# A change to a kernel

A Trainium2 kernel in Tile. Each change is traced through the code before it is run; then its result is given, and at the end why.

## The inputs

From the reference program:

~~~python
D_MODEL = 1024
BATCH = 1
SEQ = 512
DEPTH = 2
DEC_BATCH = 1
DEC_SEQ = 32
PAST_LEN = 256
CHUNK = 64
N_EVEN = (DEPTH + 1) // 2
N_ODD = DEPTH // 2
PLE_DIM = 256
RMS_EPS = 1e-6
A_WIDTH = 512
A_CONV = 3
B_WIDTH = 512
S5_GROUP = 16
S5_GROUPS = B_WIDTH // S5_GROUP
S5_STATE = 64
S5_BLOCK = 128
C_HEADS = 8
C_HEAD_DIM = 64
C_WIDTH = C_HEADS * C_HEAD_DIM
Q_BLOCK = 128
D_HEADS = 8
D_WIDTH = 512
D_HEAD_DIM = D_WIDTH // D_HEADS
GMLP_CHUNK = 128
D_FF = 2816
FFN_CONV = 3
EVEN_IN = 3 * A_WIDTH + B_WIDTH
ODD_IN = 3 * C_WIDTH + C_HEADS + 2 * D_WIDTH
MASK_VALUE = -1e30
kernel_name = "hybrid_streaming_encoder_step"
_first_inputs = setup_inputs
_narrow_inputs = setup_inputs
~~~

The reference program's inputs, by name, type and shape:

~~~text
x_prompt: float32 [1, 512, 1024]
x_sample: float32 [1, 32, 1024]
p_prompt: float32 [2, 1, 512, 256]
p_sample: float32 [2, 1, 32, 256]
cache_conv_a: float32 [1, 1, 2, 512]
state_ssm_re: float32 [1, 1, 32, 64]
state_ssm_im: float32 [1, 1, 32, 64]
cache_k: float32 [1, 1, 256, 8, 64]
cache_v: float32 [1, 1, 256, 8, 64]
cache_logf: float32 [1, 1, 256, 8]
cache_ffn_conv: float32 [2, 1, 2, 5632]
g_mix_pre: float32 [2, 1024]
g_mix_post: float32 [2, 1024]
g_ffn_pre: float32 [2, 1024]
g_ffn_post: float32 [2, 1024]
w_even_in: float32 [1, 1024, 2048]
w_conv_a: float32 [1, 3, 512]
s5_a_re: float32 [1, 32, 64]
s5_a_im: float32 [1, 32, 64]
s5_log_dt: float32 [1, 32]
s5_b_re: float32 [1, 32, 64, 16]
s5_b_im: float32 [1, 32, 64, 16]
s5_c_re: float32 [1, 32, 16, 64]
s5_c_im: float32 [1, 32, 16, 64]
s5_d: float32 [1, 32, 16]
w_glu: float32 [1, 512, 512]
w_even_out: float32 [1, 1024, 1024]
w_odd_in: float32 [1, 1024, 2568]
b_forget: float32 [1, 8]
w_spatial: float32 [1, 8, 128, 128]
b_spatial: float32 [1, 8, 128]
g_gmlp_v: float32 [1, 512]
w_odd_out: float32 [1, 1024, 1024]
w_ffn_up: float32 [2, 1024, 5632]
w_ffn_conv: float32 [2, 3, 5632]
w_ffn_down: float32 [2, 2816, 1024]
w_ple: float32 [2, 256, 1024]
w_ple_gate: float32 [2, 1024, 1024]
~~~

## The kernel

This version passes the check below. Parts that the changes do not touch are left out, as marked.

~~~python
from contextlib import ExitStack
import numpy as np
import concourse.bass as bass
import concourse.tile as tile
from concourse import mybir
from concourse._compat import with_exitstack
F32 = mybir.dt.float32
F32R = mybir.dt.float32r
I32 = mybir.dt.int32
AF = mybir.ActivationFunctionType
OP = mybir.AluOpType
PSUM = bass.MemoryType.PSUM
# ... lines 13 to 20 stand in the diff
FF_PARTS = ((0, 8), (8, 16), (16, 22))
M = 137
SS0 = 129
MAGIC = 12582912.0
LOG2E = 1.4426950408889634
EPS = 1e-6
NEG = -1e30
PC = {}
def _pc(name, n):
    PC[name] = (PC["_n"], n)
    PC["_n"] += n
PC["_n"] = 0
for _n, _w in (("g_mix_pre", 16), ("g_mix_post", 16), ("g_ffn_pre", 16), ("g_ffn_post", 16),
               ("conv_a", 12), ("hist_a", 8), ("conv_f", 264), ("a_re", 16), ("a_im", 16),
# ... lines 35 to 37 left out
NPRM = PC["_n"]
# ... lines 39 to 43 left out
    for layer in range(2):
# ... lines 45 to 55 left out
def trunk_kernel(ctx: ExitStack, tc: tile.TileContext, A: dict, dbg=None):
    nc = tc.nc
    vec, act, pool_e, pe = nc.vector, nc.scalar, nc.gpsimd, nc.tensor
    const = ctx.enter_context(tc.tile_pool(name="const", bufs=1))
    main = ctx.enter_context(tc.tile_pool(name="main", bufs=1))
    small = ctx.enter_context(tc.tile_pool(name="small", bufs=2))
    mm = ctx.enter_context(tc.tile_pool(name="mm", bufs=4, space=PSUM))
    ulist = units()
    loaded = []
    wmain = ctx.enter_context(tc.tile_pool(name="wmain", bufs=4))
# ... lines 66 to 68 left out
    def prefetch(i):
        while len(loaded) <= min(i, wsc["end"] + 3, len(ulist) - 1):
# ... lines 71 to 76 left out
            raw = rp.tile([128, 8, 128], F32, tag="raw", name="raw", bufs=rb)
            nc.sync.dma_start(raw[:, :K], A[name][idx])
            wh = wp.tile([128, 8, 128], F32R, tag="wh", name="wh", bufs=4)
# ... lines 80 to 84 left out
    def ps_tile():
        psc["n"] += 1
        p_ = psc["extra"] if psc["extra"] is not None and psc["n"] % 7 % 2 else mm
        return p_.tile([128, 512], F32, tag="mm", name="ps")
# ... lines 89 to 93 left out
    def mm_job(ps, u, ks, xh, xl, c0, n, k0=0):
        wh, wl = loaded[u]
# ... lines 96 to 102 left out
    waiting = set()
    def task(gen, *tags):
        waiting.update(tags)
        tasks.append(gen)
# ... lines 107 to 124 left out
    def phase(n, K, src, consume, delta=4, after=(None, None), each=None, halves=(0, 1), rate=2,
              lag=1, ks=None):
        us = take(n)
        if len(halves) == 1:
            seq = [(halves[0], i) for i in range(n)]
        else:
            seq = []
            for i in range(n + delta):
                if i < n:
                    seq.append((0, i))
                if i >= delta:
                    seq.append((1, i - delta))
        pend = []
        def drain():
            half, i, ps = pend.pop(0)
            need(("r", half))
            consume(half, i, ps[:, :HALVES[half][1]])
            if i == n - 1 and after[half] is not None:
                after[half]()
        for m_, (half, i) in enumerate(seq):
            if each is not None:
                each(m_)
            prefetch(us[i])
            need(("x", half))
            c0, w = HALVES[half]
            ps = ps_tile()
            xh, xl, off = src(half)
            mm_job(ps, us[i], ks or range(K), xh, xl, off, w)
            if half == halves[-1]:
                prefetch(us[i] + wsc["ring"])
            elif m_ < delta:
                prefetch(us[0] + wsc["ring"] - 1)
            pend.append((half, i, ps))
            run(rate)
            while len(pend) > lag:
                drain()
        while pend:
            drain()
    prm = const.tile([128, NPRM], F32, tag="prm", name="prm")
    nc.sync.dma_start(prm, A["prm"])
    cst = const.tile([128, NCST], F32, tag="cst", name="cst")
    ident = cst[:, 0:128]
# ... lines 167 to 171 left out
    zero = const.tile([128, 8], F32, tag="zero", name="zero")
    vec.memset(zero, 0.0)
    warm = mm.tile([128, 512], F32, tag="mm", name="warm")
    for _ in range(9):
        pe.matmul(warm[:, 0:256], zero[:, 0:1].to_broadcast([128, 128]), zero[:, 0:1].to_broadcast([128, 256]),
                  start=True, stop=True)
    act.activation(mhalf, zero[:, 0:4], AF.Gelu_apprx_tanh)
    vec.memset(mhalf, -0.5)
    def P(name, j=0, n=1):
        o, _ = PC[name]
        return prm[:, o + j:o + j + n]
    hca = const.tile([128, NUP, 2], F32, tag="hca", name="hca")
    hcs = const.tile([128, 2, NUP, 2], F32, tag="hcs", name="hcs")
    fout = const.tile([128, 2, NUP, 4], F32, tag="fout", name="fout")
    Xh = main.tile([128, 8, T], F32R, tag="xh", name="Xh")
    Xl = main.tile([128, 8, T], F32R, tag="xl", name="Xl")
    def new_h():
# ... lines 189 to 194 stand in the diff
        def add(self, src, scale=None):
            w = HALVES[self.half][1]
            first = self.ss is None
            t = small.tile([128, T - 256], F32, tag="ss%d" % self.half if first else "sq", name="sq",
# ... lines 199 to 204 left out
        def fin(self, nfeat, out=None, ps=None):
# ... lines 206 to 215 left out
            pool_e.tensor_tensor(rc[:, :nb], mc[:, :nb], mhalf[:, :nb], op=OP.pow)
# ... lines 217 to 219 left out
            rB = out if out is not None else small.tile([128, T - 256], F32, tag="rB%d" % self.half,
# ... lines 221 to 223 left out
    def split_x(k, c0, n, src, g=None):
        xh_, xl_ = Xh[:, k, c0:c0 + n], Xl[:, k, c0:c0 + n]
        act.activation(xh_, src, AF.Copy, scale=1.0 if g is None else g)
# ... lines 227 to 230 left out
    def residual(half, h, y, st, gpost, gnext, rB=None):
        c0, w = HALVES[half]
# ... lines 233 to 236 left out
        for k in range(8):
            yk, hk = y[:, k], h[:, k, c0:c0 + w]
            vec.scalar_tensor_tensor(yk, yk, P(gpost[0], gpost[1] * 8 + k), r, op0=OP.mult, op1=OP.mult)
            vec.tensor_tensor(hk, hk, yk, op=OP.add)
            split_x(k, c0, w, hk, None if gnext is None else P(gnext[0], gnext[1] * 8 + k))
            yield
        waiting.discard(("x", half))
        if rB is not None:
            for k in range(8):
                s2.add(h[:, k, c0:c0 + w])
                if k % 2:
                    yield k == 7
            rB[half] = yield from s2.fin(D)
        waiting.discard(("r", half))
    def out_proj(layer, h, y, rB, halves, rate=4, ks=None):
        st = [Stat(0), Stat(1)]
        def c_out(half, j, ps):
            act.activation(y[half][:, j], ps, AF.Copy)
            st[half].add(y[half][:, j])
        def a_out(half):
            def f():
# ... lines 258 to 264 stand in the diff
        wscope(8 + 2 * NG + 24 + 11, fs.enter_context(tc.tile_pool(name="wf%d" % layer, bufs=4)))
        psc["extra"] = fs.enter_context(tc.tile_pool(name="fp%d" % layer, bufs=3, space=PSUM))
        psc["st"] = fs.enter_context(tc.tile_pool(name="fs%d" % layer, bufs=1, space=PSUM))
        def new_y():
            return [ff.tile([128, 8, w], F32, tag="y%d" % i, name="y", bufs=1)
                    for i, (_, w) in enumerate(HALVES)]
        rB = [None, None]
        prefetch(ucur[0] + 2)
        if h is None:
            h = new_h()
            for c0, w in HALVES:
                nc.sync.dma_start(h[:, :, c0:c0 + w], A["x"][:, :, c0:c0 + w])
        out_proj(layer, h, new_y(), rB, (0, 1))
        y = new_y()
        if dbg is not None and "h_mix%d" % layer in dbg:
            nc.sync.dma_start(dbg["h_mix%d" % layer], h)
        ps_r = ff.tile([128, 2, T - SEQ], F32, tag="psr", name="psr", bufs=1)
        nc.sync.dma_start(ps_r, A["ps"][layer])
        cg = [{}, {}]
        def conv_w(tap, ct):
            return P("conv_f", (layer * 3 + tap) * NUP + ct)
        st = [Stat(0), Stat(1)]
        for p, (f0, f1) in enumerate(FF_PARTS):
            gt = [[ff.tile([128, 8, w], F32R, tag="g%d%s" % (half, s), name="g%s" % s, bufs=1)
                   for s in "hl"] for half, (_, w) in enumerate(HALVES)]
            def c_up(half, i, ps, f0=f0, gt=gt):
# ... lines 291 to 314 stand in the diff
                else:
                    g = cg[half].pop(f)
                    vec.tensor_tensor(g, g, t, op=OP.mult)
# ... lines 318 to 324 stand in the diff
                    act.activation(yk, ps, AF.Copy)
                else:
                    vec.tensor_tensor(yk, yk, ps, op=OP.add)
                if p == len(FF_PARTS) - 1:
                    st[half].add(yk)
            def a_down(half):
                def f():
                    task(residual(half, h, y[half], st[half], ("g_ffn_post", layer), None),
# ... lines 333 to 335 left out
            phase(8, f1 - f0, lambda half, gt=gt: (gt[half][0], gt[half][1], 0), c_down, delta=6, rate=2, lag=4,
                  after=(a_down(0), a_down(1)) if last else (None, None))
        nc.sync.dma_start(A["o_ffn"][:, layer], fout[:, layer])
        if dbg is not None and "h_ffn%d" % layer in dbg:
            nc.sync.dma_start(dbg["h_ffn%d" % layer], h)
# ... lines 341 to 343 left out
        pB = [[ff.tile([128, T - 256], F32R, tag="ct%d" % i, name="pB", bufs=2) for k in range(2)] for i in range(2)]
# ... lines 345 to 350 left out
        for half, (c0, w) in enumerate(HALVES):
# ... lines 352 to 361 left out
        def c_gate(half, j, ps):
            c0, w = HALVES[half]
# ... lines 364 to 380 left out
        def next_x(half):
            c0, w = HALVES[half]
            for k in range(8):
                split_x(k, c0, w, h[:, k, c0:c0 + w], P(next_g[0], next_g[1] * 8 + k))
# ... lines 385 to 387 left out
            res[half] = yield from st[half].fin(D)
            waiting.discard(("r", half))
        phase(8, 8, src_x, c_gate, delta=6, after=(a_gate(0), a_gate(1)), rate=2, lag=1)
# ... lines 391 to 393 left out
        if dbg is not None and "h_out%d" % layer in dbg:
            nc.sync.dma_start(dbg["h_out%d" % layer], h)
        fs.close()
        return h, res
    def mixer_even(h):
        ms = ExitStack()
        s5 = ms.enter_context(tc.tile_pool(name="s5", bufs=1))
        aux = ms.enter_context(tc.tile_pool(name="s5p", bufs=1, space=PSUM))
        Ec = s5.tile([128, 16, M], F32, tag="E", name="Ec", bufs=2)
        Es = s5.tile([128, 16, M], F32, tag="E", name="Es", bufs=2)
# ... lines 404 to 411 stand in the diff
        pool_e.memset(Cm, 0.0)
        def pt(shape, name):
            return s5.tile(shape, F32, tag="pt", name=name, bufs=4)
        rB = [None, None]
        rB2 = [None, None]
        def norm(half):
            c0, w = HALVES[half]
            st = Stat(half)
            for k in range(8):
                split_x(k, c0, w, h[:, k, c0:c0 + w], P("g_mix_pre", k))
# ... lines 422 to 424 left out
            for k in range(0, 8, 2):
                t = pt([128, 2, w], "sq")
                act.activation(t, h[:, k:k + 2, c0:c0 + w], AF.Square)
# ... lines 428 to 432 left out
            st.ss = small.tile([128, T - 256], F32, tag="ss%d" % half, name="ss", bufs=1)
            vec.tensor_tensor(st.ss[:, :w], s2[:, 0], s2[:, 1], op=OP.add)
            rB[half] = yield from st.fin(D, ps=aux.tile([128, 512], F32, tag="y", name="rp", bufs=2))
# ... lines 436 to 439 left out
        task(norm(0), ("x", 0), ("r", 0))
        task(norm(1), ("x", 1), ("r", 1), "h")
# ... lines 442 to 444 left out
        task(free_h())
        UV = {}
        def c_u(half, f, ps):
            if not UV:
# ... lines 449 to 452 left out
                pool_e.memset(UV["UU"][:, :, :, 128:129], 0.0)
            UU = UV["UU"]
            if half == 0:
                vec.tensor_tensor(UU[:, f, :, 0:64].rearrange("p j m -> p m j"),
                                  ps.rearrange("p (m j) -> p m j", j=4),
                                  rB[0].rearrange("p (m j) -> p m j", j=4), op=OP.mult)
            else:
                vec.tensor_tensor(UU[:, f, :, 64:128].rearrange("p j m -> p m j"),
# ... lines 461 to 468 stand in the diff
            nsb[0] += 1
            return sb[:, nsb[0] - 1]
        def tt(a, b, op, out=None):
            o = new() if out is None else out
            vec.tensor_tensor(o, a, b, op=op)
            return o
        def ts(a, s1, op0, s2=None, op1=None, out=None):
            o = new() if out is None else out
# ... lines 477 to 481 left out
        def sv(a, s, b, op0, op1, out=None):
            o = new() if out is None else out
            vec.scalar_tensor_tensor(o, a, s, b, op0=op0, op1=op1)
            return o
        def rnd(x, scale):
            k = ts(x, scale, OP.mult, MAGIC, OP.add)
            return ts(k, MAGIC, OP.subtract, out=k)
        def horner(r, cs):
            a = ts(r, float(cs[-1]), OP.mult)
            for c in cs[-2::-1]:
                sv(a, float(c), r, OP.add, OP.mult, out=a)
            return a
        it = s5.tile([128, 16], I32, tag="it", name="it", bufs=2)
        def expo(x):
            x = ts(x, 88.0, OP.min, -87.0, OP.max)
            k = rnd(x, LOG2E)
            sv(k, -0.693359375, x, OP.mult, OP.add, out=x)
            sv(k, 2.12194440e-4, x, OP.mult, OP.add, out=x)
            a = horner(x, [1.0, 1 / 2, 1 / 6, 1 / 24, 1 / 120, 1 / 720, 1 / 5040, 1 / 40320])
# ... lines 501 to 506 stand in the diff
        vec.memset(seg[:, 0:1], 0.0)
        vec.memset(seg[:, 128:129], 0.0)
        tmp = [new(), new()]
        K_ = {}
        def cmul(o, a, b):
            tt(a[0], b[0], OP.mult, out=tmp[0])
            tt(a[1], b[1], OP.mult, out=tmp[1])
            tt(tmp[0], tmp[1], OP.subtract, out=o[0])
            tt(a[0], b[1], OP.mult, out=tmp[0])
            tt(a[1], b[0], OP.mult, out=tmp[1])
            tt(tmp[0], tmp[1], OP.add, out=o[1])
        def pwi(i):
            return pw[:, i, 0], pw[:, i, 1]
        def discretize():
            nc.sync.dma_start(raw, A["s5_bc"])
            dt = expo(P("log_dt", 0, 16))
            yield
            mag = expo(tt(P("a_re", 0, 16), dt, OP.mult))
            yield
            ph = tt(P("a_im", 0, 16), dt, OP.mult)
            n = rnd(ph, 0.3183098861837907)
            p1 = 3.140625
            p2 = float(np.float32(np.pi - p1).view(np.int32) & ~0xFFF)
            p2 = float(np.int32(p2).view(np.float32))
            p3 = float(np.pi - p1 - p2)
# ... lines 532 to 536 left out
            tt(q, q, OP.mult, out=q)
            sg = ts(q, -2.0, OP.mult, 1.0, OP.add, out=q)
            yield
            r2 = tt(ph, ph, OP.mult)
            fac = [1.0]
            for i in range(1, 17):
                fac.append(fac[-1] * i)
            sn = horner(r2, [(-1) ** i / fac[2 * i + 1] for i in range(1, 7)])
            cs = horner(r2, [(-1) ** i / fac[2 * i] for i in range(1, 8)])
            sv(sn, 1.0, ph, OP.add, OP.mult, out=sn)
# ... lines 547 to 552 stand in the diff
            zr = ts(pw[:, 1, 0], 1.0, OP.subtract)
            den = tt(ar, ar, OP.mult)
            d2 = tt(ai, ai, OP.mult)
            tt(den, d2, OP.add, out=den)
            vec.reciprocal(den, den)
            fr = tt(zr, ar, OP.mult)
            tt(pw[:, 1, 1], ai, OP.mult, out=d2)
            tt(fr, d2, OP.add, out=fr)
            tt(fr, den, OP.mult, out=fr)
            fi = tt(pw[:, 1, 1], ar, OP.mult)
            tt(zr, ai, OP.mult, out=d2)
            tt(fi, d2, OP.subtract, out=fi)
            tt(fi, den, OP.mult, out=fi)
            yield
            cmul(pwi(2), pwi(1), pwi(1))
# ... lines 568 to 584 stand in the diff
                k = 1 << b
                a0, a1 = et[:, 0, :, :k], et[:, 1, :, :k]
                x0, x1 = Ec[:, :, 63 + k], Es[:, :, 63 + k]
                if b in (2, 4, 5):
                    n0, n1 = et[:, 0, :, 0], et[:, 1, :, 0]
                    vec.tensor_tensor(n0, x0, x0, op=OP.mult)
                    vec.tensor_tensor(n1, x1, x1, op=OP.mult)
                    vec.tensor_tensor(n0, n0, n1, op=OP.add)
                    vec.tensor_scalar(n0, n0, -0.5, 1.5, op0=OP.mult, op1=OP.add)
                    vec.tensor_tensor(x0, x0, n0, op=OP.mult)
                    vec.tensor_tensor(x1, x1, n0, op=OP.mult)
                fc = Ec[:, :, 63 + k:64 + k].to_broadcast([128, 16, k])
                fs_ = Es[:, :, 63 + k:64 + k].to_broadcast([128, 16, k])
                for o, x, y, op in ((Ec, Ec, Es, OP.subtract), (Es, Es, Ec, OP.add)):
                    vec.tensor_tensor(a0, x[:, :, 64:64 + k], fc, op=OP.mult)
                    vec.tensor_tensor(a1, y[:, :, 64:64 + k], fs_, op=OP.mult)
                    vec.tensor_tensor(o[:, :, 64 + k:64 + 2 * k], a0, a1, op=op)
                yield
            for o, v in ((Ec, 1.0), (Es, -1.0)):
                act.activation(o[:, :, 62::-1], o[:, :, 64:127], AF.Copy, scale=v)
                act.activation(o[:, :, SS0:M], o[:, :, 64:72], AF.Copy)
            yield
        def bq(v):
            return v[:, :, None].to_broadcast([128, 16, 16])
        def prep_b(fr, fi):
# ... lines 610 to 621 stand in the diff
            act.activation(raw[:, 1, 0], raw[:, 0, 1], AF.Copy)
        def prep_c():
            ct = Tm.rearrange("p (n i a x) c -> p n i a (x c)", n=2, i=2, a=2)
            ct = ct.rearrange("p n i a (q c) -> p n i a q c", q=16)
            for tau in range(5):
                for g in range(2):
                    s = slice(g * 64, g * 64 + 64)
                    o = Cm[s, :, :, tau, g * 16:g * 16 + 16]
                    if tau == 0:
                        act.activation(o, raw[s, 0], AF.Copy)
                        continue
                    t = ct[:, tau % 2]
                    if g == 0:
                        for i in range(2):
                            p_ = pw[:, tau, i][:, None, :, None].to_broadcast([128, 2, 16, 16])
                            pool_e.tensor_tensor(t[:, i], raw[:, i], p_, op=OP.mult)
                    pool_e.tensor_tensor(o, t[s, 0], t[s, 1], op=OP.add)
            pool_e.memset(Tm, 0.0)
            yield
        g3 = {}
        def prep_g(ch):
            q0 = 4 * ch
            G = pt([128, 2, 4, 4, 32], "G")
            g3[ch] = s5.tile([128, 2, 4, 32], F32, tag="g3", name="g3", bufs=2)
            act.activation(G.rearrange("p a b c d -> p (a b c d)"),
# ... lines 647 to 662 stand in the diff
                for i in range(4):
                    pe.transpose(ps[:, i * 128:i * 128 + 128],
                                 G[:, r, i].rearrange("p j c -> p (j c)"), ident)
                act.activation(Bm[:, r, q0:q0 + 4].rearrange("p q s -> p (q s)"), ps, AF.Copy)
            yield
        def prep_t(ch):
# ... lines 669 to 687 stand in the diff
        def front(s):
            q0 = 2 * s
            U4 = UV["U4"]
            ps = aux.tile([128, 2, 512], F32, tag="v", name="v")
            for r in range(2):
                for i in range(2):
                    pe.matmul(ps[:, r, i * M:i * M + M], Bm[:, r, q0 + i], U4[:, q0 + i], start=True, stop=True)
            v = ps[:, :, 0:2 * M].rearrange("p r (q m) -> p r q m", q=2)
            ec, es = [e_[:, q0:q0 + 2][:, None].to_broadcast([128, 2, 2, M]) for e_ in (Ec, Es)]
            t = pt([128, 4, 2, M], "rt")
            g = pt([128, 4, 2, M], "rg")
            sp = pt([128, 4, 2, M + 1], "sp")
# ... lines 700 to 704 left out
            vec.tensor_tensor(g[:, 1], t[:, 1], t[:, 2], op=OP.subtract)
            pool_e.tensor_copy(g[:, 0, :, 128], P("st_re", q0, 2))
            pool_e.tensor_copy(g[:, 1, :, 128], P("st_im", q0, 2))
            for i in range(2):
                act.activation(cv[:, :, i], seg[:, None].to_broadcast([128, 2, M]), AF.Copy, scale=K_["mag4"][:, q0 + i:q0 + i + 1])
# ... lines 710 to 719 left out
        def back(s):
            q0 = 2 * s
# ... lines 722 to 732 left out
        def scan():
            yield from prep_g(0)
            yield from prep_g(1)
            for s in range(10):
# ... lines 737 to 741 left out
                if s < 8:
                    front(s)
                    yield
                    if s % 2 == 0:
                        yield from prep_t(s // 2)
                    elif s < 5:
                        yield from prep_g(s // 2 + 2)
            shuffle(True, (2, 3))
        def shuffle(back_, fs):
            f0, f1 = fs[0], fs[-1] + 1
            for blk in range(4):
                for j in range(4):
                    a = UV["UU"][blk * 32:blk * 32 + 32, f0:f1, j, :]
                    b = UV["U4"][j * 32:j * 32 + 32].rearrange("p (f b) m -> p f b m", b=4)[:, f0:f1, blk, :]
# ... lines 756 to 763 stand in the diff
        co = s5.tile([128, 4, 4], F32, tag="co", name="co")
        gct = [None, None]
        def c_a(half, i, ps):
            c0, w = HALVES[half]
            f, kind = i // 3, i % 3
            if kind == 0:
                gct[half] = small.tile([128, T - 256], F32, tag="ss%d" % half, name="gct", bufs=1)
# ... lines 771 to 797 stand in the diff
                c0, w = HALVES[half]
                for k in range(4):
# ... lines 800 to 806 stand in the diff
        GG = [s5.tile([128, 4, 4 * M], F32R, tag="E", name="GG", bufs=2) for _ in range(2)]
        Uf = UV["UUh"][:, 0].rearrange("p (f x) -> p f x", f=4)
# ... lines 809 to 817 stand in the diff
            for o in range(4):
                ps = ps_tile()
                mm_job(ps, us[o // 2], range(4), GG[0], GG[1], jh * 2 * M, 2 * M, k0=4 * (o % 2))
                t = small.tile([128, 2 * M], F32, tag="sq", name="t", bufs=3)
                act.activation(t, ps[:, 0:2 * M], AF.Tanh, scale=0.5)
# ... lines 823 to 825 left out
                for a, b, m0, m1 in ((0, SEQ, 0, 128), (S0, T, SS0, M)):
                    xh_ = Xh[:, 4 + o, a:b].rearrange("p (m j) -> p j m", j=4)[:, 2 * jh:2 * jh + 2]
                    xl_ = Xl[:, 4 + o, a:b].rearrange("p (m j) -> p j m", j=4)[:, 2 * jh:2 * jh + 2]
                    act.activation(xh_, tv[:, :, m0:m1], AF.Copy, scale=0.5)
                    vec.scalar_tensor_tensor(xl_, tv[:, :, m0:m1], 0.5, xh_, op0=OP.mult, op1=OP.subtract)
        ms.close()
    def mixer_odd(rB):
        ms = ExitStack()
        wscope(21)
        at = ms.enter_context(tc.tile_pool(name="at", bufs=1))
        aux = ms.enter_context(tc.tile_pool(name="atp", bufs=1, space=PSUM))
# ... lines 837 to 859 left out
        def c_in(half, i, ps):
            c0, w = HALVES[half]
# ... lines 862 to 912 left out
        def norm_v(half):
            c0, w = HALVES[half]
# ... lines 915 to 995 left out
        NB = 17
# ... lines 997 to 1017 left out
        class Head:
# ... lines 1019 to 1041 left out
            def values(self, other):
# ... lines 1043 to 1046 left out
                for k in range(b + 1):
                    for x in (self, other):
                        pe.matmul(av[i][x.s, o:o + 128], VT[:, k, x.h * 64:x.h * 64 + 64],
                                  x.pT[:, k * 128:k * 128 + 128], start=(k == 0), stop=(k == b),
                                  tile_position=(0, x.hh * 64))
                if b == 3:
                    act.activation(qT[:, i, 0:SEQ], av.pop(i), AF.Copy)
        class Sample:
            def __init__(self, g):
                self.g, self.h = g, 8 + g
            def products(self):
                g = self.g
                ps = sc()
                for r in range(4):
                    i, hh = divmod(4 * g + r, 2)
                    s = slice(hh * 64, hh * 64 + 64)
                    pe.matmul(ps[32 * r:32 * r + 32, 0:288], qT[s, i, S0:T], kS[s, i], start=True, stop=True,
                              tile_position=(hh * 64, 32 * r))
# ... lines 1065 to 1093 left out
        def gmlp(i, half):
            ps = sc()
            for c in range(3 if half == 1 else 2):
                for hh in range(2):
# ... lines 1098 to 1103 left out
                    else:
                        pe.matmul(ps[s, 256:288], VS[:, 1, d], ws[0][0:32, h_, 0:32], start=True, stop=True,
                                  tile_position=(0, hh * 64))
            t = buf("t")
            vec.tensor_tensor(t[:, 0:256].rearrange("p (c t) -> p c t", c=2),
                              ps[:, 0:256].rearrange("p (c t) -> p c t", c=2),
                              bs[:, i][:, None, :].to_broadcast([128, 2, 128]), op=OP.add)
            u_ = uT[:, i, half * 256:half * 256 + 256]
            vec.tensor_tensor(u_, u_, t[:, 0:256], op=OP.mult)
            if half == 1:
                vec.tensor_tensor(t[:, 256:288], ps[:, 256:288], bs[:, i, 0:32], op=OP.add)
                vec.tensor_tensor(uT[:, i, S0:T], uT[:, i, S0:T], t[:, 256:288], op=OP.mult)
            yield
        def split(half, ks):
            c0, w = HALVES[half]
            for k in ks:
                src = qT if k < 4 else uT
                split_x(k, c0, w, src[:, k % 4, c0:c0 + w])
                if k % 2:
                    yield
            if ks[-1] == 7 or half == 1:
                waiting.discard(("x", half))
# ... lines 1126 to 1132 stand in the diff
        phase(21, 8, src_x, c_in, delta=2, each=each)
        each(100)
        task(split(0, range(8)), ("x", 0))
        task(split(1, range(8)), ("x", 1))
# ... lines 1137 to 1141 left out
    for half, (c0, w) in enumerate(HALVES):
        for k0 in (0, 4):
            nc.sync.dma_start(h[:, k0:k0 + 4, c0:c0 + w], A["x"][:, k0:k0 + 4, c0:c0 + w])
# ... lines 1145 to 1148 left out
    h, rB = tail(0, None, ("g_mix_pre", 1))
    if dbg is not None and "layer0" in dbg:
        return
    mixer_odd(rB)
    tail(1, h, None)
# ... lines 1154 to 1165 stand in the diff
        return np.ascontiguousarray(b if cols is None else b[cols])
    def quads(w):
        b = blocks(w)
        n, _, k, _ = b.shape
        m = 8 // k
        return np.ascontiguousarray(b.reshape(n // m, m, 128, k, 128).transpose(0, 2, 1, 3, 4)
# ... lines 1172 to 1179 left out
    z = np.zeros((D, 120), np.float32)
# ... lines 1181 to 1183 left out
    A["w_odd_in"] = blocks(np.concatenate(parts + [wi[:, 2056:2568], wi[:, 1544:2056]], axis=1))
# ... lines 1185 to 1194 left out
    prm = np.zeros((128, NPRM), np.float32)
# ... lines 1196 to 1239 left out
def host_results(o):
# ... lines 1241 to 1245 left out
    ff = o["o_ffn"].transpose(1, 3, 2, 0).reshape(2, 1, 4, 2 * NG * 128)
# ... lines 1247 to 1258 left out
    A = {n: nc.dram_tensor("in_" + n, a.shape, F32, kind="ExternalInput").ap() for n, a in H.items()}
    for n, shape in OUTS.items():
        A[n] = nc.dram_tensor("out_" + n, shape, F32, kind="ExternalOutput").ap()
# ... lines 1262 to 1265 left out
    return tuple(np.ascontiguousarray(a) for a in host_results({n: o["out_" + n] for n in OUTS}))
~~~

## The check

Each version is built for the chip and then run in the instruction-level simulator with its race detector on. The run must end, and the outputs must be finite and agree with the reference within bounds. A version can fail by a data race, a semaphore race, a deadlock, NaN or inf, wrong values, a read of memory that it has not written, or a refusal by the build. The simulator fills memory that was never written with NaN and refuses most reads of bytes that still belong to an earlier tile. Tile gives a tile its slot at its first write; tiles of one tag take their slots in the order in which the code first writes them, while other ready work may be reordered; a deadlock over slots is found when the kernel is built.

## Change 1, to the kernel above

~~~diff
--- before.py
+++ after.py
@@ -13,8 +13,8 @@
 D = 1024
 SEQ = 512
 DEC = 32
-T = SEQ + 2 + DEC
-S0 = SEQ + 2
+T = SEQ + DEC
+S0 = SEQ
 HALVES = ((0, 256), (256, T - 256))
 NUP = 44
 NG = 22
@@ -189,6 +189,29 @@
         return main.tile([128, 8, T], F32, tag="h", name="h")
     def src_x(half):
         return Xh, Xl, HALVES[half][0]
+    UW = 9 * 34
+    def block_view(U, half):
+        if half == 0:
+            return [U[:, j:j + 256] for j in range(3)]
+        U3 = U[:, 0:UW].rearrange("p (b c) -> p b c", c=34)
+        return [U3[:, :, j:j + 32] for j in range(3)]
+    def like(t, half):
+        return t if half == 0 else t.rearrange("p (b c) -> p b c", c=32)
+    def history(U, half, prev, cache):
+        if half == 0:
+            pool_e.memset(U[:, 0:2], 0.0)
+            return
+        U3 = U[:, 0:UW].rearrange("p (b c) -> p b c", c=34)
+        pool_e.tensor_copy(U3[:, 1:8, 0:2], U3[:, 0:7, 32:34])
+        pool_e.tensor_copy(U3[:, 0, 0:2], prev)
+        pool_e.tensor_copy(U3[:, 8, 0:2], cache)
+    def ends(U, o):
+        pool_e.tensor_copy(o, U[:, 0:UW].rearrange("p (b c) -> p b c", c=34)[:, 7:9, 32:34])
+    def taps(U, half, t, w):
+        v, t = block_view(U, half), like(t, half)
+        act.activation(t, v[2], AF.Copy, scale=w(2))
+        vec.scalar_tensor_tensor(t, v[1], w(1), t, op0=OP.mult, op1=OP.add)
+        vec.scalar_tensor_tensor(t, v[0], w(0), t, op0=OP.mult, op1=OP.add)
     class Stat:
         def __init__(self, half):
             self.half, self.ss = half, None
@@ -258,7 +281,7 @@
                 task(residual(half, h, y[half], st[half], ("g_mix_post", layer),
                               ("g_ffn_pre", layer), rB), ("x", half), ("r", half))
             return f
-        phase(8, 8, src_x, c_out, delta=6, after=(a_out(0), a_out(1)), halves=halves, rate=rate, ks=ks)
+        phase(8, 8, src_x, c_out, delta=6, after=(a_out(0), a_out(1)), halves=halves, rate=4, ks=ks)
     def tail(layer, h, next_g):
         fs = ExitStack()
         ff = fs.enter_context(tc.tile_pool(name="ff%d" % layer, bufs=2))
@@ -291,24 +314,16 @@
                 w = HALVES[half][1]
                 f, kind = f0 + i // 2, i % 2
                 ct = f + NG * kind
-                U = ff.tile([128, T - 254], F32, tag="U", name="U", bufs=3)
-                vec.tensor_tensor(U[:, 2:2 + w], ps, rB[half], op=OP.mult)
-                hist = hca[:, ct]
+                U = ff.tile([128, UW], F32, tag="U", name="U", bufs=3)
+                vec.tensor_tensor(block_view(U, half)[2], like(ps, half), like(rB[half], half), op=OP.mult)
+                history(U, half, hca[:, ct], hcs[:, layer, ct])
                 if half == 0:
-                    pool_e.memset(U[:, 0:2], 0.0)
-                    pool_e.tensor_copy(hist, U[:, 256:258])
-                else:
-                    pool_e.tensor_copy(U[:, 0:2], hist)
-                    pool_e.tensor_copy(U[:, 258:260], hcs[:, layer, ct])
+                    pool_e.tensor_copy(hca[:, ct], U[:, 256:258])
                 t = ff.tile([128, T - 256], F32, tag="ct%d" % kind, name="t", bufs=2)
                 t = t[:, :w]
-                act.activation(t, U[:, 2:2 + w], AF.Copy, scale=conv_w(2, ct))
-                vec.scalar_tensor_tensor(t, U[:, 1:1 + w], conv_w(1, ct), t, op0=OP.mult, op1=OP.add)
-                vec.scalar_tensor_tensor(t, U[:, 0:w], conv_w(0, ct), t, op0=OP.mult, op1=OP.add)
+                taps(U, half, t, lambda j: conv_w(j, ct))
                 if half == 1:
-                    fo = fout[:, layer, ct].rearrange("p (a b) -> p a b", a=2)
-                    pool_e.tensor_copy(fo[:, 0], U[:, 256:258])
-                    pool_e.tensor_copy(fo[:, 1], U[:, w:w + 2])
+                    ends(U, fout[:, layer, ct].rearrange("p (a b) -> p a b", a=2))
                 if kind == 0:
                     act.activation(t, t, AF.Gelu_apprx_tanh)
                     cg[half][f] = t
@@ -318,7 +333,7 @@
                     gh, gl = gt[half]
                     act.activation(gh[:, f - f0], g, AF.Copy)
                     vec.tensor_tensor(gl[:, f - f0], g, gh[:, f - f0], op=OP.subtract)
-            phase(2 * (f1 - f0), 8, src_x, c_up, delta=6, rate=2, lag=5 if p == 0 else 1)
+            phase(2 * (f1 - f0), 8, src_x, c_up, delta=6, rate=2, lag=6 if p == 0 else 1)
             def c_down(half, j, ps, p=p):
                 yk = y[half][:, j]
                 if p == 0:
@@ -404,8 +419,9 @@
         Bm = s5.tile([128, 2, 16, 128], F32, tag="Bm", name="Bm")
         Cm = s5.tile([128, 2, 16, 5, 32], F32, tag="Cm", name="Cm")
         Tm = s5.tile([128, 16, 128], F32, tag="Tm", name="Tm")
-        raw, bb = [Bm[:, :, q:q + 4].rearrange("p r q (b x) -> p r (q b x)", b=1)
-                   .rearrange("p r (b q c) -> p r b q c", b=2, q=16) for q in (8, 12)]
+        raw, bb = [Bm[:, :, q:q + 4].rearrange("p r q x -> p r (q x)") for q in (8, 12)]
+        raw = raw.rearrange("p r (b q c) -> p r b q c", b=2, q=16)
+        bb = bb.rearrange("p i (h r q c) -> p i h r q c", h=4, r=2, q=4)
         for o, v in ((Ec, 1.0), (Es, 0.0)):
             pool_e.memset(o[:, :, 63:64], v)
             pool_e.memset(o[:, :, 128:129], v)
@@ -461,8 +477,8 @@
                                   ps[:, 0:256].rearrange("p (m j) -> p m j", j=4),
                                   rB[1][:, 0:256].rearrange("p (m j) -> p m j", j=4), op=OP.mult)
                 vec.tensor_tensor(UU[:, f, :, SS0:M].rearrange("p j m -> p m j"),
-                                  ps[:, 258:290].rearrange("p (m j) -> p m j", j=4),
-                                  rB[1][:, 258:290].rearrange("p (m j) -> p m j", j=4), op=OP.mult)
+                                  ps[:, 256:288].rearrange("p (m j) -> p m j", j=4),
+                                  rB[1][:, 256:288].rearrange("p (m j) -> p m j", j=4), op=OP.mult)
         sb = s5.tile([128, 32, 16], F32, tag="sb", name="sb")
         nsb = [0]
         def new():
@@ -501,6 +517,7 @@
             vec.tensor_scalar(it, k, 127.0, 8388608.0, op0=OP.add, op1=OP.mult)
             return sv(a, 1.0, it.bitcast(F32), OP.add, OP.mult, out=a)
         pw = s5.tile([128, 5, 2, 16], F32, tag="pw", name="pw")
+        pg = s5.tile([128, 2, 16, 3], F32, tag="pg", name="pg")
         ya = s5.tile([128, 4, T], F32, tag="ya", name="ya")
         seg = s5.tile([128, M], F32, tag="seg", name="seg")
         vec.memset(seg, 1.0)
@@ -547,6 +564,15 @@
             tt(sn, sg, OP.mult, out=sn)
             sv(cs, 1.0, sg, OP.add, OP.mult, out=cs)
             yield
+            e2 = (new(), new())
+            e4 = (new(), new())
+            cmul(e2, (cs, sn), (cs, sn))
+            cmul(e4, e2, e2)
+            mag2 = tt(mag, mag, OP.mult)
+            K_["mag4"] = tt(mag2, mag2, OP.mult)
+            vec.tensor_copy(Ec[:, :, 64], e4[0])
+            vec.tensor_copy(Es[:, :, 64], e4[1])
+            yield
             tt(mag, cs, OP.mult, out=pw[:, 1, 0])
             tt(mag, sn, OP.mult, out=pw[:, 1, 1])
             ar, ai = P("a_re", 0, 16), P("a_im", 0, 16)
@@ -568,17 +594,9 @@
             cmul(pwi(3), pwi(2), pwi(1))
             cmul(pwi(4), pwi(2), pwi(2))
             yield
-            e2 = (new(), new())
-            e4 = (new(), new())
-            cmul(e2, (cs, sn), (cs, sn))
-            cmul(e4, e2, e2)
-            mag2 = tt(mag, mag, OP.mult)
-            K_["mag4"] = tt(mag2, mag2, OP.mult)
-            vec.tensor_copy(Ec[:, :, 64], e4[0])
-            vec.tensor_copy(Es[:, :, 64], e4[1])
-            yield
             prep_b(fr, fi)
             yield
+            yield from rotations()
         def rotations():
             et = ya.rearrange("p f t -> p (f t)")[:, 0:1024].rearrange("p (a q m) -> p a q m", a=2, q=16)
             for b in range(6):
@@ -610,12 +628,15 @@
             t = pt([128, 2, 16, 16], "bt")
             vec.tensor_tensor(t[:, 0], raw[:, 0, 0], bq(fr), op=OP.mult)
             vec.tensor_tensor(t[:, 1], raw[:, 0, 1], bq(fi), op=OP.mult)
-            vec.tensor_tensor(bb[:, 0, 0], t[:, 0], t[:, 1], op=OP.subtract)
+            t4 = t.rearrange("p i (h q) c -> p i h q c", h=4)
+            vec.tensor_tensor(bb[:, 0, :, 0], t4[:, 0], t4[:, 1], op=OP.subtract)
             vec.tensor_tensor(t[:, 0], raw[:, 0, 1], bq(fr), op=OP.mult)
             vec.tensor_tensor(t[:, 1], raw[:, 0, 0], bq(fi), op=OP.mult)
-            vec.tensor_tensor(bb[:, 0, 1], t[:, 0], t[:, 1], op=OP.add)
-            act.activation(bb[:, 1, 0], bb[:, 0, 1], AF.Copy, scale=-1.0)
-            act.activation(bb[:, 1, 1], bb[:, 0, 0], AF.Copy)
+            vec.tensor_tensor(bb[:, 0, :, 1], t4[:, 0], t4[:, 1], op=OP.add)
+            act.activation(bb[:, 1, :, 0], bb[:, 0, :, 1], AF.Copy, scale=-1.0)
+            act.activation(bb[:, 1, :, 1], bb[:, 0, :, 0], AF.Copy)
+            for i in range(2):
+                act.activation(pg[:, i].rearrange("p q j -> p j q"), pw[:, 3:0:-1, i], AF.Copy)
             act.activation(raw[:, 0, 0], raw[:, 1, 0], AF.Copy)
             act.activation(raw[:, 0, 1], raw[:, 1, 1], AF.Copy, scale=-1.0)
             act.activation(raw[:, 1, 1], raw[:, 1, 0], AF.Copy, scale=-1.0)
@@ -647,16 +668,18 @@
                            zero[:, 0:1].to_broadcast([128, 1024]), AF.Copy)
             for g in range(2):
                 s = slice(g * 64, g * 64 + 64)
-                act.activation(G[s, :, :, 3, g * 16:g * 16 + 16], bb[s, 0, :, q0:q0 + 4], AF.Copy)
+                act.activation(G[s, :, :, 3, g * 16:g * 16 + 16], bb[s, 0, ch], AF.Copy)
             act.activation(g3[ch], G[:, :, :, 3], AF.Copy)
-            for j in range(3):
-                t = [s5.tile([128, 2, 4, 16], F32, tag="gt", name="gt", bufs=2) for _ in range(2)]
-                for i in range(2):
-                    p_ = pw[:, 3 - j, i, q0:q0 + 4][:, None, :, None].to_broadcast([128, 2, 4, 16])
-                    vec.tensor_tensor(t[i], bb[:, i, :, q0:q0 + 4], p_, op=OP.mult)
-                for g in range(2):
-                    s = slice(g * 64, g * 64 + 64)
-                    vec.tensor_tensor(G[s, :, :, j, g * 16:g * 16 + 16], t[0][s], t[1][s], op=OP.add)
+            t = [s5.tile([128, 8, 3, 16], F32, tag="gt", name="gt", bufs=2) for _ in range(2)]
+            for i in range(2):
+                p_ = pg[:, i, q0:q0 + 4][:, None, :, :, None].to_broadcast([128, 2, 4, 3, 16])
+                b_ = bb[:, i, ch][:, :, :, None].to_broadcast([128, 2, 4, 3, 16])
+                vec.tensor_tensor(t[i].rearrange("p (r q) j c -> p r q j c", r=2), b_, p_, op=OP.mult)
+            vec.tensor_tensor(t[0], t[0], t[1], op=OP.add)
+            for g in range(2):
+                s = slice(g * 64, g * 64 + 64)
+                o = G[s, :, :, 0:3, g * 16:g * 16 + 16].rearrange("p r q j c -> p (r q) j c")
+                act.activation(o, t[0][s], AF.Copy)
             yield
             for r in range(2):
                 ps = aux.tile([128, 512], F32, tag="y", name="tb", bufs=2)
@@ -669,19 +692,18 @@
             q0 = 4 * ch
             G = g3.pop(ch)
             ps = aux.tile([128, 512], F32, tag="y", name="tp", bufs=2)
+            dd = s5.tile([32, 4, 32], F32, tag="dd", name="dd")
+            pool_e.tensor_tensor(dd, ident[0:32, None, 0:32].to_broadcast([32, 4, 32]),
+                                 P("d", q0, 4)[0:32, :, None].to_broadcast([32, 4, 32]), op=OP.mult)
             for i in range(4):
                 for r in range(2):
-                    for j in range(4):
-                        pe.matmul(ps[j * 32:j * 32 + 32, i * 128 + j * 32:i * 128 + 128],
-                                  G[:, r, i], Cm[:, r, q0 + i, 0:4 - j].rearrange("p t c -> p (t c)"),
-                                  start=(r == 0), stop=(r == 1), tile_position=(0, j * 32))
-            pv = ps.rearrange("p (q s) -> p q s", q=4)
-            for j in range(4):
-                s = slice(j * 32, j * 32 + 32)
-                act.activation(Tm[s, q0:q0 + 4, j * 32:128], pv[s, :, j * 32:128], AF.Copy)
-            for i in range(4):
-                vec.scalar_tensor_tensor(Tm[:, q0 + i], ident, P("d", q0 + i), Tm[:, q0 + i],
-                                         op0=OP.mult, op1=OP.add)
+                    pe.matmul(ps[0:32, i * 128:i * 128 + 128], G[:, r, i],
+                              Cm[:, r, q0 + i, 0:4].rearrange("p t c -> p (t c)"), start=(r == 0), stop=(r == 1))
+            pv = ps[0:32].rearrange("p (q s) -> p q s", q=4)
+            act.activation(Tm[0:32, q0:q0 + 4, 32:128], pv[:, :, 32:128], AF.Copy)
+            vec.tensor_tensor(Tm[0:32, q0:q0 + 4, 0:32], pv[:, :, 0:32], dd, op=OP.add)
+            for j in range(1, 4):
+                nc.sync.dma_start(Tm[j * 32:j * 32 + 32, q0:q0 + 4, j * 32:128], Tm[0:32, q0:q0 + 4, 0:128 - j * 32])
             yield
         so = s5.tile([128, 16, 4], F32, tag="so", name="so")
         SP = {}
@@ -756,8 +778,7 @@
                     nc.sync.dma_start(a if back_ else b, b if back_ else a)
         task(discretize())
         task(prep_c())
-        task(rotations())
-        phase(4, 8, src_x, c_u, delta=4, rate=4, lag=4)
+        phase(4, 8, src_x, c_u, delta=4, rate=3, lag=4)
         shuffle(False, (0, 1, 2, 3))
         task(scan())
         XCs = {}
@@ -771,27 +792,19 @@
                 vec.tensor_tensor(gct[half][:, :w], ps, rB2[half], op=OP.mult)
             elif kind == 1:
                 if half == 0:
-                    XCs[f] = s5.tile([128, T + 2], F32, tag="XC", name="XC", bufs=2)
-                XC = XCs[f]
-                vec.tensor_tensor(XC[:, 2 + c0:2 + c0 + w], ps, gct[half][:, :w], op=OP.mult)
-                if half == 0:
-                    pool_e.memset(XC[:, 0:2], 0.0)
-                else:
-                    o, _ = PC["hist_a"]
-                    pool_e.tensor_copy(XC[:, S0:S0 + 2], prm[:, o + f:o + 8:4])
-                    pool_e.tensor_copy(co[:, f, 0:2], XC[:, SEQ:SEQ + 2])
-                    pool_e.tensor_copy(co[:, f, 2:4], XC[:, T:T + 2])
+                    XCs[f] = s5.tile([128, 258 + UW], F32, tag="XC", name="XC", bufs=2)
+                XC = XCs[f][:, 258 * half:]
+                vec.tensor_tensor(block_view(XC, half)[2], like(ps, half), like(gct[half][:, :w], half), op=OP.mult)
+                o, _ = PC["hist_a"]
+                history(XC, half, XCs[f][:, 256:258], prm[:, o + f:o + 8:4])
+                if half == 1:
+                    ends(XC, co[:, f].rearrange("p (a b) -> p a b", a=2))
             else:
-                XC = XCs[f]
                 yv = ya[:, f, c0:c0 + w]
                 vec.tensor_tensor(yv, ps, rB[half], op=OP.mult)
                 t = small.tile([128, T - 256], F32, tag="sq", name="t", bufs=3)
                 t = t[:, :w]
-                act.activation(t, XC[:, 2 + c0:2 + c0 + w], AF.Copy, scale=P("conv_a", 8 + f))
-                vec.scalar_tensor_tensor(t, XC[:, 1 + c0:1 + c0 + w], P("conv_a", 4 + f), t,
-                                         op0=OP.mult, op1=OP.add)
-                vec.scalar_tensor_tensor(t, XC[:, c0:c0 + w], P("conv_a", f), t,
-                                         op0=OP.mult, op1=OP.add)
+                taps(XCs[f][:, 258 * half:], half, t, lambda j: P("conv_a", 4 * j + f))
                 vec.tensor_tensor(yv, yv, t, op=OP.mult)
         def a_a(half):
             def f():
@@ -800,7 +813,7 @@
                     split_x(k, c0, w, ya[:, k, c0:c0 + w])
             return f
         nc.sync.dma_start(hcs, A["cache_ffn"])
-        phase(12, 8, src_x, c_a, delta=2, after=(a_a(0), a_a(1)), rate=2)
+        phase(12, 8, src_x, c_a, delta=2, after=(a_a(0), a_a(1)), rate=2, lag=2)
         nc.sync.dma_start(A["o_conva"], co)
         finish()
         nc.sync.dma_start(A["o_ssm"], so)
@@ -809,9 +822,6 @@
         for f in range(4):
             act.activation(GG[0][:, f], Uf[:, f], AF.Copy)
             vec.tensor_tensor(GG[1][:, f], Uf[:, f], GG[0][:, f], op=OP.subtract)
-        z = zero.rearrange("p (a b) -> p a b", a=4)
-        act.activation(Xh[:, 4:8, SEQ:S0], z, AF.Copy)
-        act.activation(Xl[:, 4:8, SEQ:S0], z, AF.Copy)
         us = take(2)
         prefetch(us[1])
         for jh in range(2):
@@ -1126,7 +1136,7 @@
         attention = pipe()
         steps = [0]
         def each(n):
-            want = min(int(max(0, n - 9) * 123 / 100), 2 * NB + 4)
+            want = min(int(max(0, n - 8) * 128 / 100), 2 * NB + 4)
             while steps[0] < want and (steps[0] < 2 * len(blocks) or len(blocks) == NB):
                 next(attention)
                 steps[0] += 1
@@ -1154,12 +1164,11 @@
 def host_arrays(inp):
     f = {k: np.asarray(v) for k, v in inp.items()}
     A = {}
-    pad = np.zeros((2, D), np.float32)
     def feat(x):
         return np.ascontiguousarray(x.T.reshape(-1, 128, x.shape[0]).transpose(1, 0, 2))
-    A["x"] = feat(np.concatenate([f["x_prompt"][0], pad, f["x_sample"][0]]))
+    A["x"] = feat(np.concatenate([f["x_prompt"][0], f["x_sample"][0]]))
     A["p"] = np.stack([feat(f["p_prompt"][l, 0]).reshape(128, 8, 128) for l in range(2)])
-    A["ps"] = np.stack([feat(np.concatenate([pad[:, :256], f["p_sample"][l, 0]])) for l in range(2)])
+    A["ps"] = np.stack([feat(f["p_sample"][l, 0]) for l in range(2)])
     def blocks(w, cols=None):
         K, N = w.shape
         b = w.reshape(K // 128, 128, N // 128, 128).transpose(2, 1, 0, 3)
~~~

### Trace

1. The hunks in order.
- `T`, `S0`: the two pad columns go. `T` = 544, `S0` = 512, and the second half is 288 wide.
- New helpers `block_view`, `like`, `history`, `ends`, `taps`: `UW` = 306, nine blocks of 34.
- `out_proj`: `rate=4` is fixed.
- `c_up`: tag "U" grows from 292 to 306 columns and uses the helpers. `lag` goes from 5 to 6 for `p == 0` (PSUM tag "mm").
- `raw`, `bb`: views of `Bm`, with `bb` now `[p,i,h,r,q,c]`.
- `c_u`: sample columns become 256:288.
- New tile `pg`.
- `discretize`: the `e4` block moves earlier, and `rotations()` is chained at the end.
- `prep_b`: `bb` writes in the new layout, and the `pg` fill.
- `prep_g`: tag "gt" becomes `[128,8,3,16]`, with one broadcast multiply per `i`.
- `prep_t`: new tile `dd`, one matmul chain on partitions 0:32, SBUF-to-SBUF DMAs into `Tm`.
- Phase rates, the `c_a` lag, and `XC` of 258+306 columns.
- Zeroing of `Xh/Xl[:, 4:8, SEQ:S0]` is removed.
- `each` pacing changes, and the host drops `pad`.

2. Widths. Half 1 holds 256 prompt tokens and 32 sample tokens, so `like` gives 9 blocks of 32. The sample is block 8, columns 256:288, which agrees with `c_u` and with the printed `ps[s, 256:288]` in `gmlp`. `SEQ:S0` is now empty, so the removed zeroing leaves nothing unwritten. Lines left out may hold a width constant; they cannot be checked.

3. `history`, half 1. The multiply writes `U3[:, b, 2:34]` for b = 0..8.
- Block 1 takes `U3[:, 0, 32:34]`, and block 7 takes block 6's last two columns.
- Block 0 takes `prev`, and block 8 takes `cache`.
- All 306 columns are written before `taps` reads `j:j+32`, for j = 0..2.
- `ends` reads blocks 7 and 8 at 32:34, the last two prompt and last two sample values, as the old `U[:, 256:258]` and `U[:, w:w + 2]` did.
- In half 0, `hca[:, ct]` is written from `U[:, 256:258]`. With `delta=6`, half 0 of unit i drains before half 1.
- For `XC`, half 1 starts at column 258, 258+306 = 564 is the tile width, and `prev` is `XCs[f][:, 256:258]`, written in half 0. The taps `4 * j + f` equal the old 8+f, 4+f and f.

4. PSUM slots under `lag=6`. `while len(pend) > lag` lets 7 tiles live. `psc["n"] % 7 % 2` sends residues 1, 3, 5 to the extra pool (`bufs=3`) and 0, 2, 4, 6 to `mm` (`bufs=4`). Any 7 consecutive tiles are therefore 3 + 4. The eighth is taken after the first drains and has the same residue, so the slots suffice exactly. In `c_a`, `lag=2` holds 3 tiles against at least 4 slots.

5. `new()` slots. The move changes the order of the calls, not their number, so `sb` is indexed as far as before. `cs`, `sn` and `mag` are final before the moved block, and `cmul` does not overwrite them. `rotations` now follows the write of `Ec[:, :, 64]` inside one generator. It uses `ya` as scratch and might now overlap `c_a`'s first write of `ya`. `run` is left out, so this stays open.

6. `bb` layout. 512 = 4·2·4·16. `bb[:, 0, :, 0]` is `[128,4,4,16]`, matching `t4[:, 0]`. `bb[s, 0, ch]` is `[64,2,4,16]`, matching `G[s, :, :, 3, ...]`. The fill `pg[:, i]` as `p j q` from `pw[:, 3:0:-1, i]` gives `pg[i,q,j] = pw[3-j,i,q]`, the old factor. `pw[:, 1:4]` is written before `prep_b` is called.

7. `prep_g` shape of `b_`. `bb[:, i, ch]` is `[128,2,4,16]`, and `[:, :, :, None]` makes `[128,2,4,1,16]`, broadcast on j. Its free steps are r 64, q 16, j 0, c 1. The r and q dims merge because 64 = 4·16, which leaves three free dims. The output `t[i]` is contiguous.

8. `prep_g` operand `p_`. Is it encodable? `pg[:, i, q0:q0 + 4]` has q step 3 and j step 1. After `[:, None, :, :, None]` the pattern has four free dims: r (step 0, count 2), q (3, 4), j (1, 3), c (0, 16). The Trainium skill, "DVE: scalar operands, raw-bit mode, write accounting and state across instructions", names a layout `s3s3d3_tt` made of three 3-D patterns. Four dims would not fit as written. Merging q and j gives step 1, count 12, since 3 = 3·1, so the operand reduces to (0,2), (1,12), (0,16). That is three dims, and it is what the `[.., 16, 3]` order of `pg` allows. `b_` merges (r q) and `p_` merges (q j); each operand carries its own step and count pairs and both walk 384 elements in the same order. Whether the builder merges dims per operand, the Trainium skill does not say.

9. `G[s, :, :, 0:3, ...]` as `(r q)`: r step 512 = 4·128, so the merge is legal, giving `[64,8,3,16]` against `t[0][s]`. Both "gt" tiles fit `bufs=2`. The tag grows by 2 KiB, `pg` adds 384 B and `dd` 512 B, while every `T`-wide tile shrinks. The total cannot be formed.

10. `prep_t` matmuls. For each i, r = 0 has `start` and r = 1 closes the group before the next i starts. The Trainium skill, "PSUM — Partial Sum Buffer", says a start clears the written-bits of the bank and quadrant, not the data. Finished columns survive, and all 512 columns on partitions 0:32 are written before `pv` is read.

11. `prep_t` values. The old block j held `G.T @ Cm[0:4-j]` at columns `j*32:128`, with a lhsT independent of j. It equals columns `0:128 - j*32` of block 0. For j = 1 the DMA copies 96 columns to 32:128, and for j = 3 it copies 32 columns to 96:128. Source partitions are 0:32 and the destinations are disjoint, with partitions on dim 0. The reader is in `back`, left out; `Tm` is a pool tile, so the DMA write is a tracked access.

12. The diagonal term. The old code added `d[p]` at `Tm[p, q, p]` for 128 partitions. The new code adds `P("d", q0, 4)[0:32]` once and copies it to all blocks. They agree only if `d` repeats every 32 partitions. In `shuffle`, `U4[j * 32:j * 32 + 32]` holds the same 32 channels for each time offset j, so the passing code needs that repetition. `dd` is built on GpSimd from SBUF operands, and the add has a single PSUM input, both at partition 0. The zeroes below the diagonal come from `pool_e.memset(Tm, 0.0)` in `prep_c`.

13. `each` pacing. At n = 41, the last trip, `want` was min(39, 38) and is now min(42, 38). At n = 20 it goes from 13 to 15. The guard `steps[0] < 2 * len(blocks)` is unchanged. Whether a step can read keys or values that `c_in` has not yet written depends on `pipe` and `c_in`, which are left out.

14. Weighing. No printed line gives a certain fault. The riskiest new access is the four-dim broadcast `p_` in `prep_g`, where a refusal would come first, at the build. The declaration `pg = s5.tile([128, 2, 16, 3], ...)` closes it by letting q and j merge. Behind it stand the faster `each` pacing and the later `rotations` on `ya`, possible but not shown. The forecast is a pass, with a build refusal as the nearest alternative.

Verdict before the run: it passes the check (chance of passing: 57 in 100).

### Result

The version passed the check.

## Why change 1 passed

A near version deadlocked:

~~~text
DeadlockException: Deadlock detected!
Tile h_2215 (needed by I-2216, InstDMACopy from kernel.py::299) is waiting for a slot of tag 'h' (without tag= or offset=, a tile's tag is its name) of pool 'main' (bufs=1); all of that tag's slots are held by UUh_410.
Tile v_1171 (needed by I-1172, InstMatmult from kernel.py::711) is waiting for a slot of tag 'v' (without tag= or offset=, a tile's tag is its name) of pool 's5p' (bufs=1); all of that tag's slots are held by v_1035.
Tile gt_977 (needed by I-979, InstTensorTensor from kernel.py::671) is waiting for a slot of tag 'pt' of pool 's5' (bufs=4); all of that tag's slots are held by G_970, gt_976, sp_823, sp_922.
[cut]
~~~

From that version to this one (the hunks that bear on the fault; 11 others are left out):

~~~diff
--- before.py
+++ after.py
@@ -663,16 +669,16 @@
             for g in range(2):
                 s = slice(g * 64, g * 64 + 64)
-                act.activation(G[s, :, :, 3, g * 16:g * 16 + 16], bb[s, 0, :, q0:q0 + 4], AF.Copy)
+                act.activation(G[s, :, :, 3, g * 16:g * 16 + 16], bb[s, 0, ch], AF.Copy)
             act.activation(g3[ch], G[:, :, :, 3], AF.Copy)
-            t = [pt([128, 3, 2, 4, 16], "gt") for _ in range(2)]
+            t = [s5.tile([128, 8, 3, 16], F32, tag="gt", name="gt", bufs=2) for _ in range(2)]
             for i in range(2):
-                p_ = pw[:, 3:0:-1, i, q0:q0 + 4][:, :, None, :, None].to_broadcast([128, 3, 2, 4, 16])
-                b_ = bb[:, i, :, q0:q0 + 4][:, None].to_broadcast([128, 3, 2, 4, 16])
-                vec.tensor_tensor(t[i], b_, p_, op=OP.mult)
+                p_ = pg[:, i, q0:q0 + 4][:, None, :, :, None].to_broadcast([128, 2, 4, 3, 16])
+                b_ = bb[:, i, ch][:, :, :, None].to_broadcast([128, 2, 4, 3, 16])
+                vec.tensor_tensor(t[i].rearrange("p (r q) j c -> p r q j c", r=2), b_, p_, op=OP.mult)
+            vec.tensor_tensor(t[0], t[0], t[1], op=OP.add)
             for g in range(2):
                 s = slice(g * 64, g * 64 + 64)
                 o = G[s, :, :, 0:3, g * 16:g * 16 + 16].rearrange("p r q j c -> p (r q) j c")
-                a_, b_ = [x[s].rearrange("p j r q c -> p (r q) j c") for x in t]
-                vec.tensor_tensor(o, a_, b_, op=OP.add)
+                act.activation(o, t[0][s], AF.Copy)
             yield
             for r in range(2):
~~~

The easiest place to break was the slot count in `prep_g`, where three scratch tiles are live together. `G` is first written by its zero fill and stays live through the `pe.transpose` calls. Both `t` tiles are read by one instruction, so neither can be released before the other is written.

The near version drew them with `t = [pt([128, 3, 2, 4, 16], "gt") for _ in range(2)]`, so all three came from tag 'pt' (`bufs=4`). Its message shows `gt_977` waiting while `G_970`, `gt_976`, `sp_823` and `sp_922` hold the four slots. `gt_976` and `G_970` cannot be freed until `gt_977` is written. The `sp` tiles of `front` are likely released by `back`, later in `scan`; those lines are left out. The waits on 'h' and 'v' likely follow from this one. Found at build, it yields no program.

The rule comes from the message: tiles of one tag that must be live together cannot exceed `bufs`.

This version keeps `s5.tile([128, 8, 3, 16], F32, tag="gt", name="gt", bufs=2)`: two tiles, two slots of their own. `prep_g` then takes only `G` from 'pt', three slots with two `sp`. The starting kernel was protected by the same tag "gt". A chip run: not run.

The trace in hindsight. Step 9 decided it, "Both "gt" tiles fit `bufs=2`", but it never counted tag 'pt', where the near version hung. Step 14 ranked `p_` riskiest instead.

Step 13's counts hold: at n = 20 `want` goes from 13 to 15, and at n = 41, before the cap of 38, 32·123/100 gives 39 and 33·128/100 gives 42.

Steps 2, 5, 11 and 13 rested on left-out lines, step 8 on a guess about dim merging, step 12 on an inferred repetition of `d`. The pass settles these in the build and the simulator only: `p_` builds, `d` agrees, space suffices.

To carry over. When a change adds, enlarges or moves scratch tiles in a helper that runs between pipeline stages, count per tag the tiles that one instruction needs together plus those carried across stages, and compare with that tag's `bufs`.
